# A change to a kernel

A Trainium2 kernel in Tile. Each change is traced through the code before it is run; then its result is given, and at the end why.

## The inputs

From the reference program:

~~~python
D_MODEL = 1024
BATCH = 1
SEQ = 256
DEPTH = 2
HEAD_DIM = 64
N_SB_HEADS = 12
SB_WIDTH = N_SB_HEADS * HEAD_DIM
N_MEM_HEADS = 4
MEM_WIDTH = N_MEM_HEADS * HEAD_DIM
MEM_TOKENS = 256
MIX_WIDTH = SB_WIDTH + MEM_WIDTH
POOL_WINDOWS = (2, 4, 8, 16)
N_POOL_GROUPS = len(POOL_WINDOWS)
POOL_WIDTH = SB_WIDTH
POOL_GROUP = POOL_WIDTH // N_POOL_GROUPS
D_FF = -(-8 * D_MODEL // (3 * 256)) * 256
SB_BLOCK = 128
N_A_LAYERS = DEPTH // 2
N_B_LAYERS = DEPTH - N_A_LAYERS
EPS = 1e-6
DEPTH_2 = 1
PLE_DIM = 256
RMS_EPS = 1e-6
A_HEAD_DIM = 64
A_HEADS = D_MODEL // 128
A_WIDTH = A_HEADS * A_HEAD_DIM
MOBA_BLOCK = 256
MOBA_TOPK = 3
Q_CHUNK = 16
REL_BUCKETS = 32
REL_MAX_EXACT = REL_BUCKETS // 2
REL_MAX_DIST = 128
B_HEAD_DIM = 64
B_HEADS = D_MODEL // 128
B_WIDTH = B_HEADS * B_HEAD_DIM
DECAY_RANK = 64
ICLR_RANK = 64
GN_EPS = 64e-5
A_COLS = 4 * A_WIDTH
RW_COLS = 4 * B_WIDTH + DECAY_RANK + ICLR_RANK
IN_COLS = A_COLS + RW_COLS + 2 * D_MODEL
_drawn_inputs = setup_inputs
def setup_inputs(seed=0):
    out = dict(first_inputs(seed))
    for name, value in second_inputs(seed + 1).items():
        if name != "x":
            out[name + "_2"] = value
    return out
def setup_inputs(seed=0):
    import zlib
    import numpy as np
    out = dict(_drawn_inputs(seed))
    spreads = {}
    factors = {'mem_norm': 8.0,
     'b_norm_mix': 6.059,
     'k_k_2': 13.474,
     'ln_x_b_2': 4.283,
     'kv_norm': 3.185,
     'b_norm_ffn': 4.811}
    for name, (base, spread) in spreads.items():
        noise = np.random.default_rng([zlib.crc32(name.encode()), seed]).standard_normal(out[name].shape)
        drawn = base * np.exp(spread * noise) if base else spread * noise
        out[name] = __import__('jax').numpy.asarray(drawn.astype(out[name].dtype))
    for name, factor in factors.items():
        out[name] = (out[name] * factor).astype(out[name].dtype)
    return out
~~~

## The kernel

This version passes the check below. Parts that the changes do not touch are left out, as marked.

~~~python
import math
from contextlib import ExitStack
import numpy as np
import concourse.bass as bass
import concourse.tile as tile
from concourse import mybir
from concourse._compat import with_exitstack
F32 = mybir.dt.float32
F32R = mybir.dt.float32r
BF16 = mybir.dt.bfloat16
I32 = mybir.dt.int32
AF = mybir.ActivationFunctionType
ALU = mybir.AluOpType
AX = mybir.AxisListType.X
PSUM = bass.MemoryType.PSUM
DRAM = bass.MemoryType.DRAM
P = 128
T = 256
NT = 2
D = 1024
HD = 64
FF = 2816
SBW = 768
EPS = 1e-6
GN_EPS = 64e-5
WINDOWS = (2, 4, 8, 16)
LEVELS = (16, 32, 64)
TOEP = 384
HEADP = 8 * (16 * 128 + 16)
GR = 2
LAG = 2
RAW, PARTS = 4, 4
def shape_constants():
    cols = {}
    i = np.arange(P)
    cols["ident"] = np.eye(P)
    t0 = []
    t1 = []
    tx = []
    for w in WINDOWS:
        s, t = i[:, None], i[None, :]
        band = ((s <= t) & (s > t - w)).astype(np.float64)
        t0.append(band / np.minimum(t + 1, w) - np.eye(P))
        t1.append(band / w - np.eye(P))
        tx.append((((s - P) > t - w)).astype(np.float64) / w)
    cols["pool0"] = np.concatenate(t0, 1)
    cols["pool1"] = np.concatenate(t1, 1)
    cols["poolx"] = np.concatenate(tx, 1)
    s2, s1 = i[:, None], i[None, :]
    cols["sbtri"] = np.concatenate([-(s2 >= s1).astype(np.float64), -np.ones((P, P))], 1)
    cols["cinc"] = (s2 <= s1).astype(np.float64) - 0.5
    cols["half"] = np.full((P, 4), 0.5)
    lev = []
    for s in LEVELS:
        r, c = i[:, None], i[None, :]
        lev.append(((r // (2 * s) == c // (2 * s)) & (r % (2 * s) >= s) & (c % (2 * s) < s)).astype(np.float64))
    cols["lev"] = np.concatenate(lev, 1)
    hot = np.zeros((P, TOEP))
    neg = np.zeros((P, TOEP))
    for x in range(TOEP):
        d = 255 - x
        if d < 0:
            neg[:, x] = -1e30
            continue
        if d < 16:
            b = d
        else:
            b = min(31, 16 + int(np.float32(np.log(np.float32(d) / np.float32(16))) / np.float32(math.log(8)) * 16))
        hot[b, x] = 1.0
    cols["hot"] = hot
    cols["neg"] = neg
    off, at = {}, 0
    for k, v in cols.items():
        off[k] = (at, v.shape[1])
        at += v.shape[1]
    return np.ascontiguousarray(np.concatenate(list(cols.values()), 1).astype(np.float32)), off
@with_exitstack
def tile_kernel(ctx: ExitStack, tc: tile.TileContext, I, const, off, out):
    nc = tc.nc
    V, S, G, PE, SP = nc.vector, nc.scalar, nc.gpsimd, nc.tensor, nc.sync
    cp = ctx.enter_context(tc.tile_pool(name="cp", bufs=1))
    wp = ctx.enter_context(tc.tile_pool(name="wp", bufs=1))
    sm = ctx.enter_context(tc.tile_pool(name="small", bufs=8))
    pacc = ctx.enter_context(tc.tile_pool(name="pacc", bufs=2, space=PSUM))
    ptr = ctx.enter_context(tc.tile_pool(name="ptr", bufs=2, space=PSUM))
    dr = ctx.enter_context(tc.tile_pool(name="dr", bufs=1, space=DRAM))
    def cload(pool, key, rows=P, r0=0):
        o, n = off[key]
        t = pool.tile([P, n], F32, name="c_" + key)
        SP.dma_start(t[r0:r0 + rows], const[r0:r0 + rows, o:o + n])
        return t
    x = [cp.tile([P, D], F32, name=f"x{t}") for t in range(NT)]
    SP.dma_start(x[0], I["x"][0, 0:P, :])
    ident = cload(cp, "ident")
    grow = cp.tile([72, P], F32, name="grow")
    gcol_at = {}
    r = 0
    for name, n in (("a_norm_mix", 8), ("mem_norm", 8), ("a_norm_ffn", 8), ("kv_norm", 8), ("b_norm_mix", 8),
                    ("b_norm_ffn", 8), ("g_pre_2", 8), ("a_scale", 6), ("final_norm", 8)):
        src = I[name] if len(I[name].shape) == 1 else I[name][0]
        SP.dma_start(grow[r:r + n], src.rearrange("(k p) -> k p", p=P))
        gcol_at[name] = r
        r += n
    NG = r
    SP.dma_start(x[1], I["x"][0, P:T, :])
    gcol = cp.tile([P, 80], F32, name="gcol")
    ps = ptr.tile([P, 512], F32, name="tr")
# ... lines 108 to 112 left out
    one = cp.tile([P, 1], F32, name="one")
    V.memset(one, 1.0)
    def aux(k):
        return pacc.tile([P, 512], F32, name=f"aux{k}", bufs=2)
    def gains(name, c):
        a = gcol_at[name] + c
        return gcol[:, a:a + 1]
    def newton(y, v, h, n):
        w = sm.tile([P, 8], F32, name="rs_w")[:, :n]
        V.tensor_scalar(y.bitcast(I32), v.bitcast(I32), -0.5, 1597463007.0, op0=ALU.mult, op1=ALU.add)
        for _ in range(3):
            if n == 1:
                V.scalar_tensor_tensor(w, y, h, y, op0=ALU.mult, op1=ALU.mult)
            else:
                V.tensor_mul(w, y, y)
                V.tensor_mul(w, w, h)
            V.scalar_tensor_tensor(y, w, 1.5, y, op0=ALU.add, op1=ALU.mult)
        return y
    def rsqrt(v, n):
        h = sm.tile([P, 8], F32, name="rs_h")[:, :n]
        V.tensor_scalar(h, v, -0.5, None, op0=ALU.mult)
        return newton(sm.tile([P, 8], F32, name="rs_y")[:, :n], v, h, n)
    def rstd_from(y, ss):
        v = sm.tile([P, 2], F32, name="ms")
        V.tensor_scalar(v[:, 0:1], ss, 1.0 / D, EPS, op0=ALU.mult, op1=ALU.add)
        V.tensor_scalar(v[:, 1:2], ss, -0.5 / D, -0.5 * EPS, op0=ALU.mult, op1=ALU.add)
        return newton(y, v[:, 0:1], v[:, 1:2], 1)
    def rstd_of(src, name=None):
        ss = sm.tile([P, 2], F32, name="ss")
        junk = sm.tile([P, D], BF16, name="junk", bufs=1)
        S.activation(junk, src, AF.Square, accum_out=ss[:, 0:1])
        y = sm.tile([P, 1], F32, name="rs_y1") if name is None else cp.tile([P, 1], F32, name=name)
        return rstd_from(y, ss[:, 0:1])
    granules = {}
    def load_granule(srcs, nk, n, gain=None, k0=0):
        raw = wp.tile([P, 512 * GR], F32, name="raw", bufs=RAW)
        hi = wp.tile([P, 512 * GR], F32R, name="whi", bufs=PARTS)
        lo = wp.tile([P, 512 * GR], F32R, name="wlo", bufs=PARTS)
# ... lines 151 to 166 left out
    def granule(key, srcs, nk, n, gain=None, k0=0):
        if key in granules:
            return granules.pop(key)
        granules[key] = load_granule(srcs, nk, n, gain, k0)
        return granules[key]
    def mm3(acc, act, k, w, kk, first, last):
        ah, al = act
        wh, wl = w
        PE.matmul(acc, ah[:, k], wh[:, kk], start=first, stop=False)
        PE.matmul(acc, ah[:, k], wl[:, kk], start=False, stop=False)
        PE.matmul(acc, al[:, k], wh[:, kk], start=False, stop=last)
    def block(name, wsrc, kc, ranges, act, gain=None):
        n = sum(b - a for a, b in ranges)
        acc = pacc.tile([P, 512], F32, name="acc", bufs=2)
        for k0 in range(0, kc, GR):
            srcs = [wsrc[k0 * P:(k0 + GR) * P, a:b] for a, b in ranges]
            w = granule((name, ranges[0], k0), srcs, GR, n, gain, k0)
            for kk in range(GR):
                k = k0 + kk
                mm3(acc[:, :n], act, k, w, kk, k == 0, k == kc - 1)
            yield "step"
        return acc[:, :n]
    def parts(pool, tag, kc, bufs):
        return (pool.tile([P, kc, P], F32R, name=tag + "h", bufs=bufs),
                pool.tile([P, kc, P], F32R, name=tag + "l", bufs=bufs))
    def split(dst, c0, n, src, scale=None):
        h, l = dst
        hv = h[:, c0:c0 + n].rearrange("p a b -> p (a b)")
        lv = l[:, c0:c0 + n].rearrange("p a b -> p (a b)")
        if scale is None:
            S.activation(hv, src, AF.Copy)
            V.tensor_sub(lv, src, hv.bitcast(F32))
        else:
            S.activation(hv, src, AF.Copy, scale=scale)
            V.scalar_tensor_tensor(lv, src, scale, hv.bitcast(F32), op0=ALU.mult, op1=ALU.subtract)
    def transposed(src, n, ps=None):
        if ps is None:
            ps = ptr.tile([P, 512], F32, name="tr")
        for c in range(n):
            PE.transpose(ps[:, c * P:(c + 1) * P], src[:, c * P:(c + 1) * P], ident)
        return ps[:, :n * P]
    def prep(src, dst, scale=None):
        for q in range(2):
            split(dst, 4 * q, 4, transposed(src[:, 512 * q:512 * q + 512], 4), scale)
    NOSYNC = mybir.DependencyInfo(mybir.DependencyClass.NoSync, mybir.DependencyReason.DATA)
    def log_exp_tables(after):
        ld = S.add_instruction(mybir.InstLoadActFuncSet(name=nc.get_next_instruction_name(), ins=[], outs=[],
                                                        act_func_set_id=6))
        tc.add_manual_dep(ld.ins, after.ins.name, NOSYNC, reason="tables")
        return ld
    def behind(ins, ld):
        tc.add_manual_dep(ins.ins, ld.ins.name, NOSYNC, reason="tables")
    left, right = [], []
    def open_pool(name, side="left"):
        st = ExitStack()
        p = st.enter_context(tc.tile_pool(name=name, bufs=1, side=side))
        (left if side == "left" else right).append((name, st))
        return p
    def close_pool(name):
        s_ = left if left and left[-1][0] == name else right
        assert s_[-1][0] == name, (name, s_)
        s_.pop()[1].close()
    flags = set()
    pools = {}
    def pool_of(name, side="left"):
        if name not in pools:
            pools[name] = open_pool(name, side)
        return pools[name]
    def last_out(t, name):
        if t == NT - 1:
            close_pool(name)
            flags.add("closed " + name)
    b1 = pool_of("b1")
    ff = pool_of("ff", "right")
    def act1():
        return parts(b1, "actT", 8, 5)
    KT, MV = {}, {}
    shared = {}
    def mem_start():
        la = pools["la"]
        mm = [la.tile([P, D], F32, name="mem", bufs=2) for _ in range(2)]
        for m in range(2):
            SP.dma_start(mm[m], I["mem"][0, m * P:(m + 1) * P, :])
        acts = [act1() for _ in range(2)]
        for m in range(2):
            prep(mm[m], acts[m])
        shared["mem"] = acts, [rstd_of(mm[m]) for m in range(2)]
    def mem_kv(layer):
        acts, rst = shared["mem"]
        KT[layer] = b1.tile([P, 2, T], F32, name=f"KT{layer}")
        MV[layer] = [b1.tile([P, 256], F32, name=f"MV{layer}{m}") for m in range(2)]
# ... lines 258 to 266 left out
        for m in range(2):
            kt = b1.tile([P, 256], F32, name="memk", bufs=2)
# ... lines 269 to 271 left out
    def mem_attention(layer, q, cat):
        qT = b1.tile([P, 2, P], F32, name="mqT")
        S.activation(qT.rearrange("p a b -> p (a b)"), transposed(q, 2), AF.Copy, scale=HD ** -0.5)
        pm = b1.tile([P, 4, T], F32, name="mP")
        nm = sm.tile([P, 4], F32, name="mnm")
        den = sm.tile([P, 4], F32, name="mden")
# ... lines 278 to 289 left out
        rd = sm.tile([P, 4], F32, name="mrd")
        V.reciprocal(rd, den)
        pT = b1.tile([P, 2, 4, P], F32, name="mPT")
        for m in range(2):
            ps = ptr.tile([P, 512], F32, name="tr")
# ... lines 295 to 303 left out
        o = b1.tile([P, 4, HD], F32, name="mo")
# ... lines 305 to 307 left out
    def add_to_x(t, cb, acc):
        V.tensor_add(x[t][:, cb:cb + 512], acc, x[t][:, cb:cb + 512])
    def project_out(t, layer, cat):
        for cb in range(0, D, 512):
            acc = yield from block(layer + "wo", I[layer + "_w_out"][0], 8, [(cb, cb + 512)], cat)
            add_to_x(t, cb, acc)
    def ffn(t, layer):
# ... lines 315 to 318 left out
        c = sm.tile([P, 2], F32, name="ffc", bufs=4)
        V.tensor_scalar(c[:, 0:1], r, 0.5, None, op0=ALU.mult)
        V.tensor_mul(c[:, 1:2], c[:, 0:1], r)
        NB = FF // 256
        down = None
        hT = {}
        for j in range(NB + 1):
            if j < NB:
                acc = yield from block(layer + "gu", wgu, 8, [(256 * j, 256 * j + 256), (FF + 256 * j, FF + 256 * j + 256)],
                                       act, layer + "_norm_ffn")
                th = ff.tile([P, 256], F32, name="th", bufs=3)
# ... lines 330 to 346 left out
    def layer_a(t):
        la = pool_of("la")
        if t == 1:
            zero = la.tile([P, HEADP // 16], F32, name="zero")
# ... lines 351 to 353 left out
        if t == 0:
            shared["pool"] = [cload(la, "pool0"), cload(la, "pool1")]
            shared["poolx"] = cload(la, "poolx", 32, 96)
            wg = la.tile([P, 8, 192], F32, name="wg")
# ... lines 358 to 370 left out
        proj[t] = la.tile([P, D], F32, name=f"proj{t}")
# ... lines 372 to 379 left out
        pT = la.tile([P, 6, P], F32, name="poolT", bufs=2)
        for half in range(2):
            ps = ptr.tile([P, 512], F32, name="tr")
# ... lines 383 to 393 left out
        for half in range(2):
            ps = ptr.tile([P, 512], F32, name="tr")
# ... lines 396 to 411 left out
    def layer_b(t):
        lb = pool_of("lb")
        if t == 0:
            distance_biases(lb)
            tri_f = cload(lb, "sbtri")
            shared["tri"] = lb.tile([P, 2, P], F32R, name="tri")
# ... lines 418 to 422 left out
        kT[t] = lb.tile([P, 6, P], F32, name=f"kT{t}")
        vs[t] = lb.tile([P, SBW], F32, name=f"vs{t}")
        qT[t] = lb.tile([P, 6, P], F32, name=f"qT{t}")
        qm = lb.tile([P, 256], F32, name=f"qm{t}")
        def to_T(dst, c0, n, acc, scale=None):
            tmp = lb.tile([P, 512], F32, name="tmp", bufs=2)
            S.activation(tmp[:, :n * P], acc, AF.Copy, scale=rst)
            ps = transposed(tmp, n)
            dv = dst[:, c0:c0 + n].rearrange("p a b -> p (a b)")
            if scale is None:
                V.tensor_copy(dv, ps)
            else:
                V.tensor_scalar(dv, ps, scale, None, op0=ALU.mult)
        def stick(p0, n, cat):
            W = n * P
            wt, ld = {}, []
            for o in (0, 64):
                c = o // 64
                zs, sp = {}, {}
                for j in range(t, -1, -1):
# ... lines 443 to 447 left out
                    e = lb.tile([P, 512], F32, name=f"sbe{c}", bufs=2)[:, :W]
# ... lines 449 to 457 left out
                    sh = lb.tile([P, 512], F32R, name=f"sph{c}", bufs=2)[:, :W]
                    sl = lb.tile([P, 512], F32R, name=f"spl{c}", bufs=2)[:, :W]
# ... lines 460 to 462 left out
                for j in range(t, -1, -1):
# ... lines 464 to 468 left out
                    w = lb.tile([P, 512], F32, name=f"sbe{c}", bufs=2).rearrange("p (a b) -> p a b", a=4)
# ... lines 470 to 485 left out
        acc = yield from block("q", wq, 8, [(0, 512)], act, "b_norm_mix")
        to_T(qT[t], 0, 4, acc, HD ** -0.5)
        acc = yield from block("kv", wkv, 8, [(768, 1280)], act, "kv_norm")
        S.activation(vs[t][:, :512], acc, AF.Copy, scale=rst)
        cat = act1()
        stick(0, 4, cat)
        acc = yield from block("q", wq, 8, [(512, 1024)], act, "b_norm_mix")
        to_T(qT[t], 4, 2, acc[:, :256], HD ** -0.5)
        S.activation(qm, acc[:, 256:], AF.Copy, scale=rst)
        mem_attention("b", qm, cat)
# ... lines 496 to 502 left out
        yield from ffn(t, "b")
        last_out(t, "ff")
    def bcast(pool, src, n, name, bufs=1):
        t = pool.tile([P, n], F32, name=name, bufs=bufs)
        SP.dma_start(t, bass.AP(tensor=src.tensor, offset=src.offset, ap=[[0, P], [1, n]]))
        return t
    PITCH = 8 * TOEP
    sk = dr.tile([P, 8, TOEP], F32, name="skew")
    def distance_biases(bb):
        hot = cload(bb, "hot", 32)
        neg = cload(bb, "neg", 8)
        rb = bb.tile([32, 8], F32, name="rb")
        SP.dma_start(rb, I["rel_bias_2"])
        ps = ptr.tile([P, 512], F32, name="tr")
        PE.matmul(ps[:8, :TOEP], rb, hot[:32], start=True, stop=True)
        frow = bb.tile([8, TOEP], F32, name="frow")
        V.tensor_add(frow, ps[:8, :TOEP], neg[:8])
        SP.dma_start(sk.rearrange("c h x -> h c x"), frow[:, None, :].to_broadcast([8, P, TOEP]))
    w_in = I["w_in_2"][0]
    E = {}
    def silu2(dst, src, wk, name):
        th = wk.tile([P, 512], F32, name=name)
        S.activation(th, src, AF.Tanh, scale=0.5)
        V.scalar_tensor_tensor(dst, th, 1.0, src, op0=ALU.add, op1=ALU.mult)
    act2, rsth = {}, {}
    bq, bva, sza, vz, rk_, by, yr = {}, {}, {}, {}, {}, {}, {}
    def second(t):
        r2 = pool_of("r2")
        ys_ = pool_of("ys")
        eo = pool_of("eo")
        rp = pool_of("rk")
        el = pool_of("elem")
        def spread(src, n):
            return bcast(el, src, n, "bc", 4)
        act2[t] = parts(r2, f"act2{t}", 8, 1)
        if t == 0:
# ... lines 539 to 543 left out
        ss = sm.tile([P, 2], F32, name="ss")
        junk = sm.tile([P, D], BF16, name="junk", bufs=1)
        S.activation(junk, x[t], AF.Square, accum_out=ss[:, 0:1])
        V.scalar_tensor_tensor(ss[:, 1:2], ss[:, 0:1], rf, rf, op0=ALU.mult, op1=ALU.mult)
        rst = cp.tile([P, 1], F32, name=f"rst2{t}")
        rstd_from(rst, ss[:, 1:2])
        V.tensor_mul(rst, rst, rf)
        rsth[t] = cp.tile([P, 1], F32, name=f"rsth{t}")
# ... lines 552 to 554 left out
        vz[t] = r2.tile([P, D], F32, name=f"vz{t}")
        by[t] = ys_.tile([P, 512], F32, name=f"by{t}")
        yr[t] = ys_.tile([P, 4, 2, HD], F32, name=f"yr{t}")
        rk_[t] = rp.tile([P, 1152], F32, name=f"rk{t}")
        def shifted(a, b, dsts):
# ... lines 560 to 564 left out
            col = el.tile([P, 512], F32, name="col", bufs=4)
            S.activation(col[:, :n], acc, AF.Copy, scale=rst)
            prev = el.tile([P, 512], F32, name="prev", bufs=2)
# ... lines 568 to 576 left out
            for dst in dsts:
                m = dst.shape[1]
                V.tensor_add(dst, col[:, at:at + m], prev[:, at:at + m])
                at += m
        yield from shifted(512, 1024, [rk_[t][:, 512:1024]])
        yield from shifted(1856, 2176, [vz[t][:, 832:1024], rk_[t][:, 1024:1152]])
        yield from shifted(0, 512, [rk_[t][:, 0:512]])
        yield from shifted(1024, 1536, [vz[t][:, 0:512]])
        yield from shifted(1536, 1856, [vz[t][:, 512:832]])
        if t == NT - 1:
            flags.add("shifted")
        yield "shifted"
        if t == 0:
            c = {}
            c["kkc"] = bcast(el, I["k_k_2"][0], 512, "kkc")
            c["kac"] = bcast(el, I["k_a_2"][0], 512, "kac")
            c["rkc"] = bcast(el, I["r_k_2"][0].rearrange("h d -> (h d)"), 512, "rkc")
            for nm, wn, bn in (("wup", "w_up_2", "w0_2"), ("aup", "a_up_2", "a0_2")):
                c[nm] = el.tile([65, 512], F32, name=nm)
                SP.dma_start(c[nm][:64], I[wn][0])
                SP.dma_start(c[nm][64:65], I[bn])
            c["cinc"] = cload(el, "cinc")
            c["half"] = cload(el, "half")
            for tt in range(NT):
                rwkv_elem(tt, el, eo, c)
            close_pool("elem")
            close_pool("rk")
            co = pool_of("core")
            lev = cload(co, "lev")
            ST = co.tile([P, 4, HD], F32, name="ST")
            for tt in range(NT):
                rwkv_base(tt, co)
            for tt in range(NT):
                if tt:
                    scale_state(co, ST)
                for g in range(2):
                    rwkv_core(tt, g, co, lev, ST)
            close_pool("core")
            close_pool("eo")
            flags.add("core")
        yield "core"
        gp = pool_of("gates", "right")
        mo = pool_of("moba", "right")
        acc = yield from block("win", w_in, 8, [(0, 512)], act, "both")
        if t == 0:
            shared["bkT"] = mo.tile([P, 4, T], F32, name="bkT")
        def bT(dst, acc, scale):
            tmp = mo.tile([P, 512], F32, name="btmp")
            S.activation(tmp, acc, AF.Copy, scale=rst)
            V.tensor_scalar(dst, transposed(tmp, 4).rearrange("p (a b) -> p a b", a=4), scale, None, op0=ALU.mult)
        bq[t] = mo.tile([P, 4, P], F32, name=f"bqT{t}")
        bT(bq[t], acc, HD ** -0.5)
        acc = yield from block("win", w_in, 8, [(512, 1024)], act, "both")
        bT(shared["bkT"][:, :, t * P:(t + 1) * P], acc, 1.0)
        acc = yield from block("win", w_in, 8, [(1024, 1536)], act, "both")
        bva[t] = mo.tile([P, 512], F32, name=f"bva{t}")
        S.activation(bva[t], acc, AF.Copy, scale=rst)
        acc = yield from block("win", w_in, 8, [(1536, 2048)], act, "both")
        sza[t] = mo.tile([P, 512], F32, name=f"sza{t}")
        S.activation(sza[t], acc, AF.Copy, scale=rst)
# ... lines 637 to 639 left out
        for n, nm in enumerate(("ga", "gb")):
            gates[nm] = gp.tile([P, D], F32, name=f"{nm}{t}")
            for cb in range(0, D, 512):
                c0 = 4224 + n * D + cb
                acc = yield from block("win", w_in, 8, [(c0, c0 + 512)], act, "both")
                S.activation(gates[nm][:, cb:cb + 512], acc, AF.Tanh, scale=rsth[t])
        yA = [mo.tile([P, 4, P], F32R, name=f"{n}{t}") for n in ("bqT", "sza")]
        split(yA, 0, 4, transposed(by[t], 4), 0.5)
        for cb in range(0, D, 512):
            acc = yield from block("pa", I["p_a_2"][0], 4, [(cb, cb + 512)], yA)
            gt = gates["ga"][:, cb:cb + 512]
            V.scalar_tensor_tensor(gt, gt, 1.0, acc, op0=ALU.add, op1=ALU.mult)
        merged = gates["ga"]
        if t == NT - 1:
            close_pool("moba")
        b3 = pool_of("b3")
        if t == 0:
            shared["lnw"] = bcast(b3, I["ln_x_w_2"][0], 512, "lnw")
            shared["lnb"] = bcast(b3, I["ln_x_b_2"][0], 512, "lnb")
            shared["gpost"] = bcast(b3, I["g_post_2"][0], D, "gpost")
        yB = parts(b3, "yT", 4, 2)
        rwkv_out(t, b3, yB)
        for cb in range(0, D, 512):
            acc = yield from block("pb", I["p_b_2"][0], 4, [(cb, cb + 512)], yB)
            gt = gates["gb"][:, cb:cb + 512]
            V.scalar_tensor_tensor(gt, gt, 1.0, acc, op0=ALU.add, op1=ALU.mult)
            V.tensor_add(merged[:, cb:cb + 512], merged[:, cb:cb + 512], gt)
        mT = parts(b3, "mT", 8, 2)
        prep(merged, mT, 0.5)
        ys = b3.tile([P, D], F32, name="yo", bufs=2)
# ... lines 670 to 672 left out
        V.scalar_tensor_tensor(ys, ys, rstd_of(ys), shared["gpost"], op0=ALU.mult, op1=ALU.mult)
        V.scalar_tensor_tensor(x[t], x[t], shared["rf", t], ys, op0=ALU.mult, op1=ALU.add)
        hT = parts(b3, "mT", 8, 2)
        prep(x[t], hT)
        pin = b3.tile([P, 256], F32, name="pin", bufs=1)
        SP.dma_start(pin, I["p_2"][0, 0, t * P:(t + 1) * P, :])
        pa = parts(b3, "pT", 2, 2)
        split(pa, 0, 2, transposed(pin, 2))
        e_t = b3.tile([P, D], F32, name=f"e{t}")
# ... lines 682 to 684 left out
        for cb in range(0, D, 512):
            acc = yield from block("pg", I["w_ple_gate_2"][0], 8, [(cb, cb + 512)], hT)
            th = b3.tile([P, 512], F32, name="gth", bufs=1)
            S.activation(th, acc, AF.Tanh, scale=0.5)
            V.scalar_tensor_tensor(th, th, 1.0, e_t[:, cb:cb + 512], op0=ALU.add, op1=ALU.mult)
            V.scalar_tensor_tensor(x[t][:, cb:cb + 512], th, 0.5, x[t][:, cb:cb + 512], op0=ALU.mult, op1=ALU.add)
            SP.dma_start(out[0, t * P:(t + 1) * P, cb:cb + 512], x[t][:, cb:cb + 512])
    def moba(t, mo):
        ns = P * (t + 1)
        s0 = P * (1 - t)
        kT_, va = shared["bkT"], bva
        den = sm.tile([P, 8], F32, name="bden")
        mx = sm.tile([P, 8], F32, name="bmx")
        for g in range(2):
            bias = mo.tile([P, 4, T], F32, name="bias")
            G.dma_start(bias, bass.AP(tensor=sk.tensor, offset=sk.offset + 127 + g * TOEP,
                                       ap=[[PITCH - 1, P], [2 * TOEP, 4], [1, T]]))
            pm = bias[:, :, s0:]
            for h in range(4):
                hh = 2 * h + g
                o = 64 * g
                if h % 2 == 0:
                    sc = ptr.tile([P, 512], F32, name="tr")
                sv = sc[:, (h % 2) * 256:(h % 2) * 256 + ns]
                PE.matmul(sv, bq[t][o:o + 64, h], kT_[o:o + 64, h, :ns], start=True, stop=True)
                V.tensor_tensor_reduce(pm[:, h], sv, pm[:, h], 1.0, -3e38, ALU.add, ALU.max, mx[:, hh:hh + 1])
            V.tensor_scalar(mx[:, g:8:2], mx[:, g:8:2], -1.0, None, op0=ALU.mult)
            for h in range(4):
                hh = 2 * h + g
                S.activation(pm[:, h], pm[:, h], AF.Exp, bias=mx[:, hh:hh + 1], accum_out=den[:, hh:hh + 1])
            pT = mo.tile([P, 2, 4, P], F32, name="bPT")
            for j in range(t + 1):
                ps = ptr.tile([P, 512], F32, name="tr")
                for h in range(4):
                    PE.transpose(ps[:, h * P:(h + 1) * P], pm[:, h, j * P:(j + 1) * P], ident)
                (S.copy if j else V.tensor_copy)(pT[:, j], ps.rearrange("p (a b) -> p a b", a=4))
            po = ptr.tile([P, 512], F32, name="tr")
            for h in range(4):
                hh = 2 * h + g
                for j in range(t + 1):
                    PE.matmul(po[:, h * HD:h * HD + HD], pT[:, j, h], va[j][:, hh * HD:hh * HD + HD],
                              start=(j == 0), stop=(j == t))
            rd = sm.tile([P, 4], F32, name="brd")
            V.reciprocal(rd, den[:, g:8:2])
            V.tensor_mul(by[t].rearrange("p (h two d) -> p h two d", h=4, two=2)[:, :, g],
                         po[:, :256].rearrange("p (h d) -> p h d", h=4), rd[:, :, None].to_broadcast([P, 4, HD]))
        V.tensor_mul(by[t], by[t], sza[t])
    def h3(ap):
        return ap.rearrange("p (h d) -> p h d", h=8)
    def b8(ap):
        return ap[:, :, None].to_broadcast([P, 8, HD])
    def rwkv_elem(t, el, eo, c):
        R, K = rk_[t][:, :512], rk_[t][:, 512:1024]
        d = {}
        def tl(name):
            tag = {"lw": "col", "aa": "col", "E2": "col", "E3": "col", "E1": "prev", "kk": "prev"}.get(name, name)
            return el.tile([P, 512], F32, name=tag, bufs={"col": 4, "prev": 2}.get(tag, 1))
        wadT = el.tile([65, 2, P], F32, name="wadT")
# ... lines 743 to 745 left out
        S.activation(wadT[:64, 0], ps[:64, :P], AF.Tanh)
        V.tensor_copy(wadT[:64, 1], ps[:64, P:2 * P])
        V.memset(wadT[64:65], 1.0)
        pw = aux(t)
        PE.matmul(pw, wadT[:, 0], c["wup"], start=True, stop=True)
        lw = tl("lw")
        S.activation(lw, pw, AF.Tanh, scale=0.5)
        cc = -0.5 * math.exp(-0.5)
        V.tensor_scalar(lw, lw, cc, cc, op0=ALU.mult, op1=ALU.add)
        pa = aux(t)
        PE.matmul(pa, wadT[:, 1], c["aup"], start=True, stop=True)
        a = tl("aa")
        S.activation(a, pa, AF.Tanh, scale=0.5)
        V.tensor_scalar(a, a, 0.5, 0.5, op0=ALU.mult, op1=ALU.add)
        pl = aux(t)
        PE.matmul(pl, c["cinc"], lw, start=True, stop=True)
        E2, E3, E1 = tl("E2"), tl("E3"), tl("E1")
        S.activation(E2, pl, AF.Exp)
        S.activation(E3, pl, AF.Exp, scale=-1.0)
        V.tensor_sub(E1, pl, lw)
        S.activation(E1, E1, AF.Exp)
        pm = aux(t)
        for j in range(4):
            PE.matmul(pm[:, 4 * j:4 * j + 4], lw[:, j * P:(j + 1) * P], c["half"], start=True, stop=True)
        d["mid"] = eo.tile([P, 16], F32, name=f"mid{t}")
        V.tensor_copy(d["mid"], pm[:, :16])
        kk = tl("kk")
        G.tensor_mul(kk, K, c["kkc"])
        sq = tl("sq")
        S.activation(sq, kk, AF.Square)
        n2 = sm.tile([P, 8], F32, name="n2")
        V.reduce_sum(n2, h3(sq), axis=AX)
        V.tensor_scalar(n2, n2, 1e-24, None, op0=ALU.max)
        rs = rsqrt(n2, 8)
        V.tensor_mul(h3(kk), h3(kk), b8(rs))
        k2 = tl("k2")
        V.scalar_tensor_tensor(k2, a, -1.0, c["kac"], op0=ALU.add, op1=ALU.mult)
        V.scalar_tensor_tensor(k2, k2, 1.0, K, op0=ALU.add, op1=ALU.mult)
        own = eo if t == 0 else el
        d["bt"] = own.tile([P, 512], F32, name="bt")
        d["kt"] = own.tile([P, 512], F32, name="kt")
        V.tensor_mul(d["bt"], kk, a)
        V.tensor_mul(d["bt"], d["bt"], E3)
        V.tensor_mul(d["kt"], k2, E3)
        V.tensor_mul(E2, E2, R)
        V.scalar_tensor_tensor(E1, kk, -1.0, E1, op0=ALU.mult, op1=ALU.mult)
        G.tensor_mul(sq, R, c["rkc"])
        V.tensor_mul(sq, sq, k2)
        d["bon"] = pools["ys"].tile([P, 8], F32, name=f"bon{t}")
        V.reduce_sum(d["bon"], h3(sq), axis=AX)
        d["AR"] = eo.tile([P, 4, 2, P], F32, name=f"AR{t}")
        d["bT"] = eo.tile([P, 4, P], F32, name=f"wbT{t}")
        d["kT"] = eo.tile([P, 4, P], F32, name=f"wkT{t}")
        for n, (src, dst) in enumerate(((E1, d["AR"][:, :, 0]), (d["bt"], d["bT"]), (d["kt"], d["kT"]), (E2, d["AR"][:, :, 1]))):
            (S.copy if n % 2 else V.tensor_copy)(dst, transposed(src, 4, aux(t)).rearrange("p (a b) -> p a b", a=4))
        E[t] = d
    def cols_of(tl3, s, which):
        v = tl3.rearrange("p h (n two s) -> p h n two s", two=2, s=s)
        return v[:, :, :, which]
    lsk = [dr.tile([8, HEADP], F32, name=f"lsk{t}") for t in range(NT)]
    xsk = [dr.tile([8, HEADP], F32, name=f"xsk{t}") for t in range(NT)]
    def of_rows(sk_, g):
        return bass.AP(tensor=sk_.tensor, offset=sk_.offset + 4 * g * HEADP, ap=[[P, P], [HEADP, 4], [1, P]])
    def of_blocks(sk_):
        return bass.AP(tensor=sk_.tensor, offset=sk_.offset, ap=[[HEADP // 8, 64], [P, 16], [1, 16]])
    def keep(ap, step, op):
        G.affine_select(ap, ap, pattern=[[0, 4], [step, P]], base=0, channel_multiplier=-step, compare_op=op, fill=0.0)
    def rwkv_base(t, co):
        AR, bTt = E[t]["AR"], E[t]["bT"]
        E[t]["L"] = []
        for g in range(2):
            o = 64 * g
            pL = aux(g)
            for h in range(4):
                PE.matmul(pL[:, h * P:(h + 1) * P], AR[o:o + 64, h, 0], bTt[o:o + 64, h], start=True, stop=True)
            L = co.tile([P, 4, P], F32, name=f"L{g}", bufs=2)
            S.copy(L, pL.rearrange("p (a b) -> p a b", a=4))
            keep(L, -1, ALU.is_gt)
            G.dma_start(of_rows(lsk[t], g), L)
            E[t]["L"].append(L)
        Lb = co.tile([64, 16, 16], F32, name="Lb")
        SP.dma_start(Lb, of_blocks(lsk[t]))
        Xb = co.tile([64, 16, 16], F32, name="Xb")
        tb = co.tile([64, 16, 16], F32, name="tb")
        G.affine_select(Xb, one[:64, 0:1, None].to_broadcast([64, 16, 16]), pattern=[[1, 16], [-1, 16]], base=0,
                        channel_multiplier=0, compare_op=ALU.is_equal, fill=0.0)
        for j in range(15):
            n = 15 - j
            V.tensor_mul(tb[:, :n, :j + 1], Lb[:, j + 1:, j:j + 1].to_broadcast([64, n, j + 1]),
                         Xb[:, j:j + 1, :j + 1].to_broadcast([64, n, j + 1]))
            V.tensor_add(Xb[:, j + 1:, :j + 1], Xb[:, j + 1:, :j + 1], tb[:, :n, :j + 1])
        SP.dma_start(of_blocks(xsk[t]), Xb)
    def rwkv_core(t, g, co, lev, ST):
        d = E[t]
        AR, bTt, kTt = d["AR"], d["bT"], d["kT"]
        o = 64 * g
        def t4(name, bufs=1):
            return co.tile([P, 4, P], F32, name=f"{name}{g}", bufs=bufs)
        L = d["L"][g]
        idb = ident[:, None, :].to_broadcast([P, 4, P])
        X, Z = t4("X"), t4("Z")
        SP.dma_start(X, of_rows(xsk[t], g))
        ps = aux(g)
        for h in range(4):
            PE.transpose(ps[:, h * P:(h + 1) * P], X[:, h], ident)
        V.tensor_copy(Z, ps.rearrange("p (a b) -> p a b", a=4))
        pB = aux(g)
        for h in range(4):
            PE.matmul(pB[:, h * P:(h + 1) * P], bTt[o:o + 64, h], AR[o:o + 64, h, 1], start=True, stop=True)
        MB = t4("MB")
        S.copy(MB, pB.rearrange("p (a b) -> p a b", a=4))
        keep(MB, 1, ALU.is_ge)
        KA, MK = t4("KA"), t4("MK")
        for q in range(2):
            pK = aux(g)
            for h2 in range(2):
                h = 2 * q + h2
                PE.matmul(pK[:, h2 * 256:h2 * 256 + 256], kTt[o:o + 64, h], AR[o:o + 64, h], start=True, stop=True)
            pv = pK.rearrange("p (h w t) -> p h w t", h=2, w=2)
            S.copy(KA[:, 2 * q:2 * q + 2], pv[:, :, 0])
            S.copy(MK[:, 2 * q:2 * q + 2], pv[:, :, 1])
        keep(KA, 1, ALU.is_gt)
        keep(MK, 1, ALU.is_ge)
        for n, s in enumerate(LEVELS):
            Lm = t4("Lm")
            G.tensor_mul(Lm, L, lev[:, None, n * P:(n + 1) * P].to_broadcast([P, 4, P]))
            T1 = t4("T1", 2)
            G.affine_select(T1, one[:, 0:1, None].to_broadcast([P, 4, P]), pattern=[[0, 4], [1, P]], base=0,
# ... lines 874 to 877 left out
            for h in range(4):
                PE.matmul(ptv[:, h], Lm[:, h], Z2[:, h], start=True, stop=True)
            V.tensor_add(cols_of(T1, s, 1), ptv, cols_of(idb, s, 1))
            px = aux(g)
            pxv = px.rearrange("p (w h n s) -> p w h n s", w=2, h=4, s=s)
            for h in range(4):
                PE.matmul(pxv[:, 0, h], X[:, h], cols_of(T1, s, 1)[:, h], start=True, stop=True)
            V.tensor_copy(Z2, pxv[:, 0])
            if s < 64:
                for h in range(4):
                    PE.matmul(pxv[:, 1, h], T1[:, h], X1[:, h], start=True, stop=True)
                S.copy(X1, pxv[:, 1])
        pr_ = aux(g)
        for h in range(4):
            hh = 2 * h + g
            PE.matmul(pr_[:, h * HD:h * HD + HD], KA[:, h], vz[t][:, hh * HD:hh * HD + HD], start=True, stop=(t == 0))
            if t:
                PE.matmul(pr_[:, h * HD:h * HD + HD], AR[o:o + 64, h, 0], ST[o:o + 64, h], start=False, stop=True)
        rhs = co.tile([P, 256], F32, name=f"rhs{g}")
        V.tensor_copy(rhs, pr_[:, :256])
        pu = aux(g)
        for h in range(4):
            PE.matmul(pu[:, h * HD:h * HD + HD], Z[:, h], rhs[:, h * HD:h * HD + HD], start=True, stop=True)
        U = co.tile([P, 256], F32, name=f"U{g}")
        S.copy(U, pu[:, :256])
        if t == 0:
            pS = aux(g)
            for h in range(4):
                hh = 2 * h + g
                so = pS[o:o + 64, h * HD:h * HD + HD]
                PE.matmul(so, d["kt"][:, hh * HD:hh * HD + HD], vz[t][:, hh * HD:hh * HD + HD], start=True, stop=False)
                PE.matmul(so, d["bt"][:, hh * HD:hh * HD + HD], U[:, h * HD:h * HD + HD], start=False, stop=True)
            S.copy(ST[o:o + 64], pS[o:o + 64, :256].rearrange("p (a b) -> p a b", a=4))
        yps = aux(g)
        for h in range(4):
            hh = 2 * h + g
            yo = yps[:, h * HD:h * HD + HD]
            PE.matmul(yo, MK[:, h], vz[t][:, hh * HD:hh * HD + HD], start=True, stop=False)
            if t:
                PE.matmul(yo, AR[o:o + 64, h, 1], ST[o:o + 64, h], start=False, stop=False)
            PE.matmul(yo, MB[:, h], U[:, h * HD:h * HD + HD], start=False, stop=True)
        V.tensor_copy(yr[t][:, :, g], yps[:, :256].rearrange("p (a b) -> p a b", a=4))
    def scale_state(co, ST):
        ms = sm.tile([P, 16], F32, name="ms16")
        V.tensor_add(ms, E[0]["mid"], E[1]["mid"])
        S.activation(ms, ms, AF.Exp)
        V.tensor_mul(ST, ST, ms.rearrange("p (a b) -> p a b", b=4)[:, :, 0:1].to_broadcast([P, 4, HD]))
    def rwkv_out(t, co, yB):
        yps = yr[t].rearrange("p a b c -> p (a b c)")
        mean = sm.tile([P, 8], F32, name="gnm")
        V.reduce_sum(mean, h3(yps), axis=AX)
        V.tensor_scalar(mean, mean, 1.0 / HD, None, op0=ALU.mult)
        y = co.tile([P, 512], F32, name="ry")
        V.tensor_sub(h3(y), h3(yps), b8(mean))
        sq = co.tile([P, 512], F32, name="rsq")
        S.activation(sq, y, AF.Square)
        var = sm.tile([P, 8], F32, name="gnv")
        V.reduce_sum(var, h3(sq), axis=AX)
        V.tensor_scalar(var, var, 1.0 / HD, GN_EPS, op0=ALU.mult, op1=ALU.add)
        rs = rsqrt(var, 8)
        V.tensor_mul(h3(y), h3(y), b8(rs))
        V.tensor_mul(y, y, shared["lnw"])
        V.tensor_add(y, y, shared["lnb"])
        V.tensor_mul(h3(sq), h3(vz[t][:, :512]), b8(E[t]["bon"]))
        V.tensor_add(y, y, sq)
        silu2(sq, vz[t][:, 512:], co, "rth")
        V.tensor_mul(y, y, sq)
        split(yB, 0, 4, transposed(y, 4), 0.5)
    def stream(t):
        yield from layer_a(t)
        yield from layer_b(t)
        yield from second(t)
    streams = [stream(t) for t in range(NT)]
    at, wait = [0] * NT, [None] * NT
    done = [False] * NT
    def advance(t):
        if done[t] or (wait[t] and wait[t] not in flags):
            return False
        tok = next(streams[t], None)
        if tok is None:
            done[t] = True
        elif tok == "step":
            at[t] += 1
            wait[t] = None
        elif tok == "aside":
            wait[t] = None
        else:
            wait[t] = tok
        return True
    while not all(done):
        moved = advance(0)
        while not done[1] and (at[1] < at[0] - LAG or not moved):
            if not advance(1):
                break
            moved = True
        assert moved
    while right:
        right.pop()[1].close()
    while left:
        left.pop()[1].close()
_INS = ['x', 'mem', 'mem_norm', 'a_norm_mix', 'a_w_in', 'a_w_group', 'a_scale', 'a_w_mem_kv', 'a_w_out', 'a_norm_ffn',
        'a_w_gu', 'a_w_down', 'kv_norm', 'w_kv', 'b_norm_mix', 'b_w_q', 'b_w_mem_kv', 'b_w_out', 'b_norm_ffn', 'b_w_gu',
        'b_w_down', 'final_norm', 'p_2', 'g_pre_2', 'w_in_2', 'rel_bias_2', 'mu_shift_2', 'w0_2', 'w_up_2', 'a0_2',
        'a_up_2', 'k_k_2', 'k_a_2', 'r_k_2', 'ln_x_w_2', 'ln_x_b_2', 'p_a_2', 'p_b_2', 'w_out_2', 'g_post_2',
        'w_ple_up_2', 'w_ple_gate_2']
def kernel(**inputs):
    import concourse.bacc as _bacc
    from concourse.bass_utils import run_bass_kernel_spmd as _run
    nc = _bacc.Bacc("TRN2", target_bir_lowering=False, num_devices=1)
    arrays, args = {}, {}
    for name in _INS:
        a = np.ascontiguousarray(inputs[name])
        arrays[f"in_{name}_dram"] = a
        args[name] = nc.dram_tensor(f"in_{name}_dram", a.shape, mybir.dt.from_np(a.dtype), kind="ExternalInput").ap()
    consts, off = shape_constants()
    arrays["in_shape_constants_dram"] = consts
    cap = nc.dram_tensor("in_shape_constants_dram", consts.shape, F32, kind="ExternalInput").ap()
    out = nc.dram_tensor("out_0_dram", (1, T, D), F32, kind="ExternalOutput").ap()
    with tile.TileContext(nc) as tc:
        tile_kernel(tc, args, cap, off, out)
    r = _run(nc, [arrays], core_ids=[0])
    return r.results[0]["out_0_dram"]
~~~

## The check

Each version is built for the chip and then run in the instruction-level simulator with its race detector on. The run must end, and the outputs must be finite and agree with the reference within bounds. A version can fail by a data race, a semaphore race, a deadlock, NaN or inf, wrong values, a read of memory that it has not written, or a refusal by the build. The simulator fills memory that was never written with NaN and refuses most reads of bytes that still belong to an earlier tile. Tile gives a tile its slot at its first write; tiles of one tag take their slots in the order in which the code first writes them, while other ready work may be reordered; a deadlock over slots is found when the kernel is built.

## Change 1, to the kernel above

~~~diff
--- before.py
+++ after.py
@@ -1,5 +1,6 @@
 import math
 from contextlib import ExitStack
+from itertools import zip_longest
 import numpy as np
 import concourse.bass as bass
 import concourse.tile as tile
@@ -30,6 +31,7 @@
 GR = 2
 LAG = 2
 RAW, PARTS = 4, 4
+SIDE = 2
 def shape_constants():
     cols = {}
     i = np.arange(P)
@@ -587,34 +589,7 @@
             flags.add("shifted")
         yield "shifted"
         if t == 0:
-            c = {}
-            c["kkc"] = bcast(el, I["k_k_2"][0], 512, "kkc")
-            c["kac"] = bcast(el, I["k_a_2"][0], 512, "kac")
-            c["rkc"] = bcast(el, I["r_k_2"][0].rearrange("h d -> (h d)"), 512, "rkc")
-            for nm, wn, bn in (("wup", "w_up_2", "w0_2"), ("aup", "a_up_2", "a0_2")):
-                c[nm] = el.tile([65, 512], F32, name=nm)
-                SP.dma_start(c[nm][:64], I[wn][0])
-                SP.dma_start(c[nm][64:65], I[bn])
-            c["cinc"] = cload(el, "cinc")
-            c["half"] = cload(el, "half")
-            for tt in range(NT):
-                rwkv_elem(tt, el, eo, c)
-            close_pool("elem")
-            close_pool("rk")
-            co = pool_of("core")
-            lev = cload(co, "lev")
-            ST = co.tile([P, 4, HD], F32, name="ST")
-            for tt in range(NT):
-                rwkv_base(tt, co)
-            for tt in range(NT):
-                if tt:
-                    scale_state(co, ST)
-                for g in range(2):
-                    rwkv_core(tt, g, co, lev, ST)
-            close_pool("core")
-            close_pool("eo")
-            flags.add("core")
-        yield "core"
+            yield "closed ff"
         gp = pool_of("gates", "right")
         mo = pool_of("moba", "right")
         acc = yield from block("win", w_in, 8, [(0, 512)], act, "both")
@@ -652,6 +627,7 @@
         merged = gates["ga"]
         if t == NT - 1:
             close_pool("moba")
+        yield "core"
         b3 = pool_of("b3")
         if t == 0:
             shared["lnw"] = bcast(b3, I["ln_x_w_2"][0], 512, "lnw")
@@ -689,6 +665,35 @@
             V.scalar_tensor_tensor(th, th, 1.0, e_t[:, cb:cb + 512], op0=ALU.add, op1=ALU.mult)
             V.scalar_tensor_tensor(x[t][:, cb:cb + 512], th, 0.5, x[t][:, cb:cb + 512], op0=ALU.mult, op1=ALU.add)
             SP.dma_start(out[0, t * P:(t + 1) * P, cb:cb + 512], x[t][:, cb:cb + 512])
+    def rwkv():
+        el, eo = pools["elem"], pools["eo"]
+        c = {}
+        c["kkc"] = bcast(el, I["k_k_2"][0], 512, "kkc")
+        c["kac"] = bcast(el, I["k_a_2"][0], 512, "kac")
+        c["rkc"] = bcast(el, I["r_k_2"][0].rearrange("h d -> (h d)"), 512, "rkc")
+        for nm, wn, bn in (("wup", "w_up_2", "w0_2"), ("aup", "a_up_2", "a0_2")):
+            c[nm] = el.tile([65, 512], F32, name=nm)
+            SP.dma_start(c[nm][:64], I[wn][0])
+            SP.dma_start(c[nm][64:65], I[bn])
+        c["cinc"] = cload(el, "cinc")
+        c["half"] = cload(el, "half")
+        for t in range(NT):
+            yield from rwkv_elem(t, el, eo, c)
+        close_pool("elem")
+        close_pool("rk")
+        co = pool_of("core")
+        lev = cload(co, "lev")
+        ST = co.tile([P, 4, HD], F32, name="ST")
+        for t in range(NT):
+            yield from rwkv_base(t, co)
+        for t in range(NT):
+            if t:
+                scale_state(co, ST)
+            for _ in zip_longest(*[rwkv_core(t, g, co, lev, ST) for g in range(2)]):
+                yield
+        close_pool("core")
+        close_pool("eo")
+        flags.add("core")
     def moba(t, mo):
         ns = P * (t + 1)
         s0 = P * (1 - t)
@@ -746,6 +751,11 @@
         S.activation(wadT[:64, 0], ps[:64, :P], AF.Tanh)
         V.tensor_copy(wadT[:64, 1], ps[:64, P:2 * P])
         V.memset(wadT[64:65], 1.0)
+        kk = tl("kk")
+        G.tensor_mul(kk, K, c["kkc"])
+        sq = tl("sq")
+        S.activation(sq, kk, AF.Square)
+        yield
         pw = aux(t)
         PE.matmul(pw, wadT[:, 0], c["wup"], start=True, stop=True)
         lw = tl("lw")
@@ -754,9 +764,11 @@
         V.tensor_scalar(lw, lw, cc, cc, op0=ALU.mult, op1=ALU.add)
         pa = aux(t)
         PE.matmul(pa, wadT[:, 1], c["aup"], start=True, stop=True)
+        yield
         a = tl("aa")
         S.activation(a, pa, AF.Tanh, scale=0.5)
         V.tensor_scalar(a, a, 0.5, 0.5, op0=ALU.mult, op1=ALU.add)
+        yield
         pl = aux(t)
         PE.matmul(pl, c["cinc"], lw, start=True, stop=True)
         E2, E3, E1 = tl("E2"), tl("E3"), tl("E1")
@@ -764,40 +776,43 @@
         S.activation(E3, pl, AF.Exp, scale=-1.0)
         V.tensor_sub(E1, pl, lw)
         S.activation(E1, E1, AF.Exp)
+        yield
         pm = aux(t)
         for j in range(4):
             PE.matmul(pm[:, 4 * j:4 * j + 4], lw[:, j * P:(j + 1) * P], c["half"], start=True, stop=True)
         d["mid"] = eo.tile([P, 16], F32, name=f"mid{t}")
         V.tensor_copy(d["mid"], pm[:, :16])
-        kk = tl("kk")
-        G.tensor_mul(kk, K, c["kkc"])
-        sq = tl("sq")
-        S.activation(sq, kk, AF.Square)
+        yield
         n2 = sm.tile([P, 8], F32, name="n2")
         V.reduce_sum(n2, h3(sq), axis=AX)
         V.tensor_scalar(n2, n2, 1e-24, None, op0=ALU.max)
         rs = rsqrt(n2, 8)
         V.tensor_mul(h3(kk), h3(kk), b8(rs))
+        yield
         k2 = tl("k2")
         V.scalar_tensor_tensor(k2, a, -1.0, c["kac"], op0=ALU.add, op1=ALU.mult)
         V.scalar_tensor_tensor(k2, k2, 1.0, K, op0=ALU.add, op1=ALU.mult)
         own = eo if t == 0 else el
+        yield
         d["bt"] = own.tile([P, 512], F32, name="bt")
         d["kt"] = own.tile([P, 512], F32, name="kt")
         V.tensor_mul(d["bt"], kk, a)
         V.tensor_mul(d["bt"], d["bt"], E3)
         V.tensor_mul(d["kt"], k2, E3)
+        yield
         V.tensor_mul(E2, E2, R)
         V.scalar_tensor_tensor(E1, kk, -1.0, E1, op0=ALU.mult, op1=ALU.mult)
         G.tensor_mul(sq, R, c["rkc"])
         V.tensor_mul(sq, sq, k2)
         d["bon"] = pools["ys"].tile([P, 8], F32, name=f"bon{t}")
         V.reduce_sum(d["bon"], h3(sq), axis=AX)
+        yield
         d["AR"] = eo.tile([P, 4, 2, P], F32, name=f"AR{t}")
         d["bT"] = eo.tile([P, 4, P], F32, name=f"wbT{t}")
         d["kT"] = eo.tile([P, 4, P], F32, name=f"wkT{t}")
         for n, (src, dst) in enumerate(((E1, d["AR"][:, :, 0]), (d["bt"], d["bT"]), (d["kt"], d["kT"]), (E2, d["AR"][:, :, 1]))):
             (S.copy if n % 2 else V.tensor_copy)(dst, transposed(src, 4, aux(t)).rearrange("p (a b) -> p a b", a=4))
+            yield
         E[t] = d
     def cols_of(tl3, s, which):
         v = tl3.rearrange("p h (n two s) -> p h n two s", two=2, s=s)
@@ -823,6 +838,7 @@
             keep(L, -1, ALU.is_gt)
             G.dma_start(of_rows(lsk[t], g), L)
             E[t]["L"].append(L)
+            yield
         Lb = co.tile([64, 16, 16], F32, name="Lb")
         SP.dma_start(Lb, of_blocks(lsk[t]))
         Xb = co.tile([64, 16, 16], F32, name="Xb")
@@ -834,6 +850,8 @@
             V.tensor_mul(tb[:, :n, :j + 1], Lb[:, j + 1:, j:j + 1].to_broadcast([64, n, j + 1]),
                          Xb[:, j:j + 1, :j + 1].to_broadcast([64, n, j + 1]))
             V.tensor_add(Xb[:, j + 1:, :j + 1], Xb[:, j + 1:, :j + 1], tb[:, :n, :j + 1])
+            if j % 3 == 2:
+                yield
         SP.dma_start(of_blocks(xsk[t]), Xb)
     def rwkv_core(t, g, co, lev, ST):
         d = E[t]
@@ -849,12 +867,14 @@
         for h in range(4):
             PE.transpose(ps[:, h * P:(h + 1) * P], X[:, h], ident)
         V.tensor_copy(Z, ps.rearrange("p (a b) -> p a b", a=4))
+        yield
         pB = aux(g)
         for h in range(4):
             PE.matmul(pB[:, h * P:(h + 1) * P], bTt[o:o + 64, h], AR[o:o + 64, h, 1], start=True, stop=True)
         MB = t4("MB")
         S.copy(MB, pB.rearrange("p (a b) -> p a b", a=4))
         keep(MB, 1, ALU.is_ge)
+        yield
         KA, MK = t4("KA"), t4("MK")
         for q in range(2):
             pK = aux(g)
@@ -864,6 +884,7 @@
             pv = pK.rearrange("p (h w t) -> p h w t", h=2, w=2)
             S.copy(KA[:, 2 * q:2 * q + 2], pv[:, :, 0])
             S.copy(MK[:, 2 * q:2 * q + 2], pv[:, :, 1])
+            yield
         keep(KA, 1, ALU.is_gt)
         keep(MK, 1, ALU.is_ge)
         for n, s in enumerate(LEVELS):
@@ -878,6 +899,7 @@
             for h in range(4):
                 PE.matmul(ptv[:, h], Lm[:, h], Z2[:, h], start=True, stop=True)
             V.tensor_add(cols_of(T1, s, 1), ptv, cols_of(idb, s, 1))
+            yield
             px = aux(g)
             pxv = px.rearrange("p (w h n s) -> p w h n s", w=2, h=4, s=s)
             for h in range(4):
@@ -887,6 +909,7 @@
                 for h in range(4):
                     PE.matmul(pxv[:, 1, h], T1[:, h], X1[:, h], start=True, stop=True)
                 S.copy(X1, pxv[:, 1])
+            yield
         pr_ = aux(g)
         for h in range(4):
             hh = 2 * h + g
@@ -895,11 +918,13 @@
                 PE.matmul(pr_[:, h * HD:h * HD + HD], AR[o:o + 64, h, 0], ST[o:o + 64, h], start=False, stop=True)
         rhs = co.tile([P, 256], F32, name=f"rhs{g}")
         V.tensor_copy(rhs, pr_[:, :256])
+        yield
         pu = aux(g)
         for h in range(4):
             PE.matmul(pu[:, h * HD:h * HD + HD], Z[:, h], rhs[:, h * HD:h * HD + HD], start=True, stop=True)
         U = co.tile([P, 256], F32, name=f"U{g}")
         S.copy(U, pu[:, :256])
+        yield
         if t == 0:
             pS = aux(g)
             for h in range(4):
@@ -908,6 +933,7 @@
                 PE.matmul(so, d["kt"][:, hh * HD:hh * HD + HD], vz[t][:, hh * HD:hh * HD + HD], start=True, stop=False)
                 PE.matmul(so, d["bt"][:, hh * HD:hh * HD + HD], U[:, h * HD:h * HD + HD], start=False, stop=True)
             S.copy(ST[o:o + 64], pS[o:o + 64, :256].rearrange("p (a b) -> p a b", a=4))
+        yield
         yps = aux(g)
         for h in range(4):
             hh = 2 * h + g
@@ -916,6 +942,7 @@
             if t:
                 PE.matmul(yo, AR[o:o + 64, h, 1], ST[o:o + 64, h], start=False, stop=False)
             PE.matmul(yo, MB[:, h], U[:, h * HD:h * HD + HD], start=False, stop=True)
+        yield
         V.tensor_copy(yr[t][:, :, g], yps[:, :256].rearrange("p (a b) -> p a b", a=4))
     def scale_state(co, ST):
         ms = sm.tile([P, 16], F32, name="ms16")
@@ -950,6 +977,9 @@
     streams = [stream(t) for t in range(NT)]
     at, wait = [0] * NT, [None] * NT
     done = [False] * NT
+    side = rwkv()
+    def aside(n):
+        return sum(1 for _ in zip(range(n), side))
     def advance(t):
         if done[t] or (wait[t] and wait[t] not in flags):
             return False
@@ -959,6 +989,8 @@
         elif tok == "step":
             at[t] += 1
             wait[t] = None
+            if t == 0 and "shifted" in flags:
+                aside(SIDE)
         elif tok == "aside":
             wait[t] = None
         else:
@@ -970,7 +1002,8 @@
             if not advance(1):
                 break
             moved = True
-        assert moved
+        if not moved:
+            assert aside(1)
     while right:
         right.pop()[1].close()
     while left:
~~~

### Trace

1. Hunks in order. (a) Import of `zip_longest`. (b) `SIDE = 2`. (c) In `second`, the RWKV section goes and t=0 gets `yield "closed ff"`; pools `gates` and `moba` now open while `elem`, `rk`, `eo` or `core` are open. (d) `yield "core"` moves to just before `b3`. (e) New generator `rwkv()` holds the removed section and runs the two `rwkv_core` groups alternately. (f) `rwkv_elem`: yields; `kk` (tag "prev") and `sq` move ahead of `lw`. (g) Yields in `rwkv_base` and `rwkv_core` (PSUM tags aux0, aux1). (h) Driver: `side`, `aside`, two side steps after each t=0 step once "shifted" is set, and `assert aside(1)` when nothing moves.

2. Does the last assert trip? `aside(n)` is `sum(1 for _ in zip(range(n), side))`. The range is asked first, so no side step is swallowed. The call that runs the generator to its end yields nothing, so an `aside(1)` that did this would return 0 and stop the build. Whether the end falls there needs a count.
Yields per `rwkv_elem`: after sq, pa, a, E1, mid, kk, k2, kt, bon = 9, plus 4 in the transpose loop = 13; two t give 26. `rwkv_base`: 2 for g, plus j = 2, 5, 8, 11, 14 = 7; two t give 14. `rwkv_core`: Z, MB, two q, three levels times 2, rhs, U, after the ST block, after yps = 14; zipped pairs give 14 per t, so 28. Total 68; the 69th next ends the generator.

3. t=0 steps after "shifted": four "win" blocks of 8/GR = 4 steps make 16; two gates times two cb times 4 make 16; two "pa" blocks of 2 steps make 4. That is 36 steps, so up to 72 side calls. Step 34 brings the 68th yield, and step 35's first call runs the tail: `close_pool("core")`, `close_pool("eo")`, `flags.add("core")`. The end falls inside `aside(SIDE)`, whose result is not tested. t=0 reaches `yield "core"` after step 36 with the flag set. The assert on `aside(1)` is not reached on that path.

4. Can t=0 stick at `yield "closed ff"`? "shifted" is set by t=1 inside `second(1)`, which follows `last_out(t, "ff")` in `layer_b(1)`. That call adds "closed ff", so the flag precedes it. The wait is met at once.

5. Pool stacks. When the side starts, both calls of `second` have run `pool_of("elem")`, so no one looks it up afresh after closing. Left top is elem, then rk; `core` opens on eo and closes before eo. `b3` opens on the left only after the flag, so it is not above core. `close_pool("moba")` finds it on top of the right stack (gates, moba). It runs in t=1, which trails t=0, so t=0's moba uses are already traced. The name assertions hold.

6. Space is the real question, since gates and moba now lie beside elem or core. Per-partition bytes, visible tiles only, rounding small ones to 32.
cp: x 8192, ident 512, grow 512, gcol 320, small columns about 400: about 9950. wp: 12 slots of 4096 = 49152. small: about 4480 plus junk 2048 = about 6530. Base about 65630.
r2: act2 16384 + vz 8192 = 24576. ys: 8192 + 64 = 8256. eo: AR 8192, wbT and wkT 8192, bt and kt 4096, mid 128 = 20608.
elem phase: rk 9216; elem has bc 8192 (if 512 wide), col 8192, prev 4096, kkc, kac and rkc 6144, wup and aup 4096, cinc and half about 544, wadT 1024, sq and k2 4096, bt and kt 4096 = about 40480. Sum about 49700.
core phase: lev 1536, ST 1024, L 8192, Lb, Xb and tb 3072, six t4 tags times two g 24576, T1 8192, rhs and U 4096 = 50688. This phase is the larger.
Right: gates 16384; moba has bkT, bias and bPT 12288, btmp 2048, bqT, bva and sza 12288 = 26624. Together 43008.
Total about 65630 + 24576 + 8256 + 20608 + 50688 + 43008 = 212766. Against about 208 KiB, it is just inside. A further 2048-byte scratch in moba, possible in the unprinted lines before the gates, would go over; a scratch under tag "btmp" would not. The printed lines show no overflow, but the margin is a few hundred bytes at most and the total cannot be closed exactly.

7. Tag order in `rwkv_elem`. "prev" has 2 slots: kk, then E1, where before E1 came first. kk(0)'s last use is `V.scalar_tensor_tensor(E1, kk, -1.0, E1, ...)`, and E1(0)'s is its transpose; both precede kk(1) in code. "sq" has one slot; sq(0)'s last reader is the `d["bon"]` reduction, before sq(1). "col" takes lw, aa, E2, E3 per t, four slots, in unchanged order. Moved `G.tensor_mul(kk, K, c["kkc"])` reads SBUF only, legal for GpSimd; K comes from `shifted`, finished for both t, and kkc from its DMA. No slot cycle follows.

8. PSUM. acc, tr, aux0, aux1 at two banks each fill 8 banks. In `second` the streams use acc and tr; the unprinted start of `rwkv_elem` may use tr too, but it holds no yield. `pa` is held over a yield, but no new tile takes its tag before `a` reads it. `yps` is held over a yield while the other group uses the other aux tag. `pS` and `yps` of one g lie on different requests, and start flags clear bits in their own bank only. Alternating g means row tiles 0 and 64 follow closely on TensorE; the Trainium skill's PSUM page makes different row tiles in one bank a collision, but aux0 and aux1 are different banks, so the new adjacency is between banks.

9. State across groups. `ST[o:o + 64]` is written by each g on its own half at t=0, and `scale_state` comes after the zip has drained both. At t=1 each g reads its own half after the scale. Does zip_longest leave a tail unrun? It stops only when both generators are exhausted, so both `yr` copies are issued. `vz` and `act2` live in r2, open throughout.

10. Shared `small` tags between side and streams: `rs`, `n2` and newton's scratch are made and used between two yields, except n2 and sq, whose uses also end before theirs. `E[t]` is set after elem's last yield and first read by `rwkv_base`, which follows both elem calls. `rwkv_out` reads `yr` and bon after "core". Each read has an earlier writer in trace order, so Tile has the dependence to order. DRAM `lsk`, `xsk` are per t with unchanged writer-then-reader order.

11. Granules: t=0 loads and t=1 pops under the same keys, in the same block order, with the same LAG; the side uses no granules. The two-part "b3" section still interleaves at the same lag as before.

12. Weighing: yield count (69 against 72), stack order, tags and banks close. The riskiest new access is the placing of `gates` and `moba` beside `core`, where the visible sum stays just under 208 KiB; a build refusal for space is the main alternative. The forecast is that the version passes.

Verdict before the run: it passes the check (chance of passing: 73 in 100).

### Result

The version passed the check.

## Why change 1 passed

A near version read memory that it had not written, or went out of bounds:

~~~text
RuntimeError: Attempt to read data for sbuf tensor yr0_5461 (id: 914) accessed memory that's potentially conflicting with
  - actTl_2994 (line 192, id: 500)
~~~

From that version to this one:

~~~diff
--- before.py
+++ after.py
@@ -1,4 +1,5 @@
 import math
 from contextlib import ExitStack
+from itertools import zip_longest
 import numpy as np
 import concourse.bass as bass
@@ -689,5 +690,5 @@
             if t:
                 scale_state(co, ST)
-            for _ in zip(*[rwkv_core(t, g, co, lev, ST) for g in range(2)]):
+            for _ in zip_longest(*[rwkv_core(t, g, co, lev, ST) for g in range(2)]):
                 yield
         close_pool("core")
~~~

The change could most easily have broken at the end of each `rwkv_core` pair. Each call has 14 yields, and its last line, after the last yield, is `V.tensor_copy(yr[t][:, :, g], yps[:, :256]...)`. A consumer that stops early drops that line.

In round 15 plain `zip` advances the g=0 generator first. That generator issues its own copy and ends, so `zip` stops without advancing g=1, and the copy into `yr[t][:, :, 1]` is never emitted for either t. `zip_longest` goes on until both generators are exhausted, so both halves of `yr` are written before `flags.add("core")`. This rule comes from the code and Python's iteration; that the checker refused this read of bytes still belonging to an earlier tile comes from the message.

The near version's message fits: a read of `yr0` met bytes conflicting with `actTl`, an earlier `b1` tile. The message does not name the reading line; likely it is `V.reduce_sum(mean, h3(yps), axis=AX)` in `rwkv_out(0)`, the first reader in code order. The g=1 copy into `ST` is not affected, because it stands before the 13th yield.

The flag is also reached: the side takes 26 + 14 + 28 = 68 yields, and t=0 offers 2 × 36 = 72 calls before its `yield "core"`.

On a chip. No chip run of this version is shown, and a pass in the simulator leaves that open.

The trace in hindsight. The forecast was right. Step 9 decided it: it asked whether the zip leaves a tail unrun and closed it with both `yr` copies issued. Step 12 instead called the placing of `gates` and `moba` the riskiest access; the near run shows the tail was the live danger.

Step 10 is false in "except n2 and sq": `n2` is made and last read between two neighbouring yields, and `sq` is an `el` tile, not a `small` tag, held across 8 yields, from before the first to the `d["bon"]` reduction.

Steps 2 and 3 recount to 68 yields and 36 steps; step 6 recounts to 212766 of about 208 KiB. Its "about 400" for columns is a guess, and its moba total and step 8's start of `rwkv_elem` rest on left-out lines. The pass settles that the pools fit.

To carry over. When straight-line emitters become generators run in lockstep, check that the driver exhausts every one of them, since code after a generator's last yield is lost if the loop stops at the first to finish. Here that code was the only write of half a tile.
